# A change to a kernel

A Trainium2 kernel in Tile for eight cores. Each change is traced through the code before it is run; then its result is given, and at the end why.

## The inputs

From the reference program:

~~~python
D_MODEL = 1024
BATCH = 1
SEQ = 1024
DEPTH = 1
GRID_W = 64
CTX_LEN = 256
ATT_HEADS = 16
ATT_KV_HEADS = 4
ATT_HEAD_DIM = 64
ATT_GROUP = ATT_HEADS // ATT_KV_HEADS
WINDOW = 128
ATT_BLOCK = 128
ROPE_BASE = 10000.0
ATT_SCALE = ATT_HEAD_DIM ** -0.5
ML_HEADS = 4
ML_QK_DIM = 128
ML_V_DIM = 256
ML_CHUNK = 128
D_FF = 2816
CONV_W = 3
EPS = 1e-6
NEG_INF = -1e30
ATT_Q_W = ATT_HEADS * ATT_HEAD_DIM
ATT_KV_W = ATT_KV_HEADS * ATT_HEAD_DIM
ML_QK_W = ML_HEADS * ML_QK_DIM
ML_V_W = ML_HEADS * ML_V_DIM
ML_GATE_W = 2 * 2 * ML_HEADS
IN_SPLITS = (ATT_Q_W, ATT_KV_W, ATT_KV_W, ML_QK_W, ML_QK_W, ML_V_W, ML_V_W, ML_GATE_W, D_MODEL, D_MODEL)
IN_W = ATT_Q_W + 2 * ATT_KV_W + 2 * ML_QK_W + 2 * ML_V_W + ML_GATE_W + 2 * D_MODEL
kernel_name = "hybrid_mlstm_swa_dit_layer"
_drawn_inputs = setup_float32
def setup_float32(seed: int = 0) -> dict:
    key = jax.random.key(0)
    ks = jax.random.split(key, 24)
    f32 = jnp.float32
    def nrm(k, shape, scale):
        return jax.random.normal(k, shape, f32) * scale
    gate_offset = jnp.array([0.0, 3.0], f32).reshape(1, 1, 2, 1)
    return {
        "x": nrm(ks[0], (BATCH, SEQ, D_MODEL), 1.0),
        "c": nrm(ks[1], (BATCH, D_MODEL), 1.0),
        "ctx": nrm(ks[2], (BATCH, CTX_LEN, D_MODEL), 1.0),
        "c_ctx": nrm(ks[3], (D_MODEL,), 1.0),
        "w_mod": nrm(ks[4], (DEPTH, D_MODEL, 6 * D_MODEL), 0.5 * D_MODEL ** -0.5),
        "b_mod": nrm(ks[5], (DEPTH, 6 * D_MODEL), 0.02),
        "norm1_w": 1.0 + nrm(ks[6], (DEPTH, D_MODEL), 0.02),
        "w_in": nrm(ks[7], (DEPTH, D_MODEL, IN_W), D_MODEL ** -0.5),
        "q_norm_w": 1.0 + nrm(ks[8], (DEPTH, ATT_HEAD_DIM), 0.02),
        "k_norm_w": 1.0 + nrm(ks[9], (DEPTH, ATT_HEAD_DIM), 0.02),
        "attn_sink": nrm(ks[10], (DEPTH, ATT_HEADS), 0.5),
        "ml_gate_b": gate_offset + nrm(ks[11], (DEPTH, 2, 2, ML_HEADS), 0.3),
        "ml_norm_w": 1.0 + nrm(ks[12], (DEPTH, ML_V_W), 0.02),
        "w_branch_att": nrm(ks[13], (DEPTH, ATT_Q_W, D_MODEL), ATT_Q_W ** -0.5),
        "w_branch_ml": nrm(ks[14], (DEPTH, ML_V_W, D_MODEL), ML_V_W ** -0.5),
        "w_out": nrm(ks[15], (DEPTH, D_MODEL, D_MODEL), D_MODEL ** -0.5),
        "norm2_w": 1.0 + nrm(ks[16], (DEPTH, D_MODEL), 0.02),
        "w_up": nrm(ks[17], (DEPTH, D_MODEL, 2 * D_FF), D_MODEL ** -0.5),
        "conv_w": nrm(ks[18], (DEPTH, CONV_W, 2 * D_FF), CONV_W ** -0.5),
        "conv_b": nrm(ks[19], (DEPTH, 2 * D_FF), 0.02),
        "w_down": nrm(ks[20], (DEPTH, D_FF, D_MODEL), D_FF ** -0.5),
    }
def setup_float32(seed=0):
    import zlib
    import numpy as np
    out = dict(_drawn_inputs(seed))
    spreads = {}
    factors = {'ctx': 4.151,
     'b_mod': 2.872,
     'norm1_w': 8.0,
     'q_norm_w': 8.0,
     'k_norm_w': 8.0,
     'attn_sink': 8.0,
     'ml_norm_w': 33.067,
     'norm2_w': 8.0,
     'conv_b': 8.0}
    for name, (base, spread) in spreads.items():
        noise = np.random.default_rng([zlib.crc32(name.encode()), seed]).standard_normal(out[name].shape)
        drawn = base * np.exp(spread * noise) if base else spread * noise
        out[name] = jnp.asarray(drawn.astype(out[name].dtype))
    for name, factor in factors.items():
        out[name] = (out[name] * factor).astype(out[name].dtype)
    return out
def setup_inputs():
    return {k: jnp.asarray(v).astype(jnp.bfloat16) for k, v in setup_float32(0).items()}
~~~

## The kernel

This version passes the check below.

~~~python
import numpy as np
import ml_dtypes
from concourse import mybir, bass
BF = mybir.dt.bfloat16
FP = mybir.dt.float16
F32 = mybir.dt.float32
A = mybir.ActivationFunctionType
O = mybir.AluOpType
X = mybir.AxisListType.X
RG = [list(range(8))]
EPS = 1e-6
KS = 1.0 / 16.0
CORES = ("core_a", "core_b", "hbm")
def input_shard_spec():
    return {
        "ctx": (None, CORES, None),
        "attn_sink": (None, CORES),
        "ml_gate_b": (None, None, None, ("core_a", "core_b")),
        "ml_norm_w": (None, CORES),
    }
def _consts():
    eye = np.eye(128, dtype=np.float32)
    blk = np.zeros((128, 128), np.float32)
    blk[:64, :64] = 1.0
    blk[64:, 64:] = 1.0
    perm = np.zeros((128, 128), np.float32)
    for m in range(128):
        if m % 64 < 32:
            perm[m + 32, m] = -1.0
        else:
            perm[m - 32, m] = 1.0
    tok = np.arange(1024)
    inv = 10000.0 ** (-np.arange(16, dtype=np.float32) / 16.0)
    ang = np.concatenate([(tok // 64)[:, None] * inv, (tok % 64)[:, None] * inv], axis=1).astype(np.float32)
    idx = np.arange(128) % 32
    cos = np.cos(ang).T[idx]
    sin = np.sin(ang).T[idx]
    c16 = np.concatenate([blk / 64.0, perm, cos, sin], axis=1).astype(np.float16)
    q = np.arange(128)[:, None]
    k = np.arange(128)[None, :]
    NEG = -1e30
    mL = np.where(k >= q, 0.0, NEG)
    mR = np.where(k <= q, 0.0, NEG)
    cbf = np.concatenate([eye, mL, mR, mL.T, mR.T], axis=1).astype(ml_dtypes.bfloat16)
    pre = np.zeros((128, 42), np.float32)
    pen = np.full((128, 42), NEG, np.float32)
    fo = list(range(10))
    bo = [1, 0] + list(range(9, 1, -1))
    for base, order in ((0, fo), (32, bo)):
        for a in range(10):
            for b in range(a):
                pre[base + order[b], base + order[a]] = 1.0
                pen[base + order[a], base + order[b]] = 0.0
    s = np.arange(128)[:, None]
    t = np.arange(128)[None, :]
    capf = np.where(s <= t, 0.0, NEG)
    capb = np.where(s >= t, 0.0, NEG)
    cf = np.concatenate([eye, pre, pen, capf, capb], axis=1).astype(np.float32)
    return c16, cbf, cf
def kernel(tc, ins, outs):
    nc = tc.nc
    V, S, T, G, SP = nc.vector, nc.scalar, nc.tensor, nc.gpsimd, nc.sync
    pid = SP.partition_id()
    out = outs[0][0]
    n16, nbf, nf = _consts()
    d16 = nc.inline_tensor(n16)
    dbf = nc.inline_tensor(nbf)
    df = nc.inline_tensor(nf)
    def act(o, i, f, **kw):
        return S.activation(o, i, f, **kw)
    w_mod = ins["w_mod"][0].rearrange("(k p) (g n) -> p k g n", p=128, g=6)
    w_in = ins["w_in"][0].rearrange("(k p) n -> p k n", p=128)
    with tc.sbuf_pool(name="pers", bufs=1) as pers, tc.psum_pool(name="ps", bufs=1) as pp:
        def ps(shape, dt=F32, tag="mm", bufs=2):
            return pp.tile(shape, dt, name="ps_" + tag, tag=tag, bufs=bufs)
        def ps2(shape=(128, 2, 512)):
            return pp.tile(list(shape), F32, name="ps_S", tag="S", bufs=2)
        precm = tc.sbuf_pool(name="pre", bufs=1)
        prep = precm.__enter__()
        p1cm = tc.sbuf_pool(name="ph1", bufs=1)
        p1 = p1cm.__enter__()
        p0cm = tc.sbuf_pool(name="ph0", bufs=1, side="right")
        p0 = p0cm.__enter__()
        c16 = p1.tile([128, n16.shape[1]], FP, name="c16")
        cbf = pers.tile([128, nbf.shape[1]], BF, name="cbf")
        idb_t = pers.tile([128, 128], BF, name="idb_t")
        idh_t = p1.tile([128, 128], FP, name="idh_t")
        cf = p1.tile([128, nf.shape[1]], F32, name="cf")
        rowA = p0.tile([32, 128], BF, name="rowA")
        rowB = p0.tile([128, 128], BF, name="rowB")
        rowC = p0.tile([56, 128], BF, name="rowC")
        xo = pers.tile([128, 1024], BF, name="xo")
        xc = p0.tile([32, 1024], BF, name="xc", tag="sq1")
        wm0 = [p0.tile([128, 8, 128], BF, name=f"wm0{g}", tag=("Wga", "Wgm")[g]) for g in range(2)]
        wm1 = [p0.tile([128, 8, 128], BF, name=f"wm1{g}", tag=f"wm1{g % 2}") for g in range(4)]
        hp = pid // 2
        def wt_(nm, n):
            return p0.tile([128, 8, n], BF, name=nm)
        def wl(dst, n, off):
            SP.dma_start(out=dst, in_=w_in[:, :, bass.ds(off, n)])
        xin = ins["x"][0]
        SP.dma_start(out=rowA[0:8, :], in_=ins["c"][0].rearrange("(k p) -> k p", p=128))
        S.dma_start(out=idb_t[:], in_=dbf[:, 0:128])
        S.dma_start(out=rowA[8:16, :], in_=ins["c_ctx"].rearrange("(k p) -> k p", p=128))
        for g in (0, 1):
            SP.dma_start(out=wm0[g][:], in_=w_mod[:, :, g, bass.ds(pid * 128, 128)])
        S.dma_start(out=xo[:], in_=xin[bass.ds(S.partition_id() * 128, 128), :])
        SP.dma_start(out=rowA[24:30, :], in_=ins["b_mod"][0].rearrange("(g n) -> g n", g=6)[:, bass.ds(pid * 128, 128)])
        S.dma_start(out=rowA[16:24, :], in_=ins["norm1_w"][0].rearrange("(k p) -> k p", p=128))
        SP.dma_start(out=rowA[30:31, :], in_=ins["ml_norm_w"][:, :])
        S.dma_start(out=xc[:], in_=ins["ctx"][0])
        wvg = wt_("wvg", 196)
        wg16 = wt_("wg16", 16)
        Wk, Wq, Wmk, Wmq, Wmo, Wga, Wgm = wt_("Wk", 64), wt_("Wq", 128), wt_("Wmk", 128), wt_("Wmq", 128), wt_("Wmo", 128), wt_("Wga", 128), wt_("Wgm", 128)
        wl(wvg[:, :, 0:64], 64, 1280 + hp * 64)
        wl(wvg[:, :, 64:192], 128, 2560 + pid * 128)
        SP.dma_start(out=wg16[:], in_=w_in[:, :, 4608:4624])
        sk = pers.tile([128, 2], BF, name="sk")
        gb = pers.tile([128, 4], BF, name="gb")
        idb = idb_t[:]
        mLb, mRb, mLT, mRT = (cbf[:, 128 * i:128 * i + 128] for i in range(1, 5))
        idh = idh_t[:]
        V.tensor_copy(idh, idb)
        blk = c16[:, 0:128]
        prm = c16[:, 128:256]
        cos, sin = c16[:, 256:1280], c16[:, 1280:2304]
        idf = cf[:, 0:128]
        pre = cf[0:42, 128:170]
        pen = cf[0:42, 170:212]
        capf, capb = cf[:, 212:340], cf[:, 340:468]
        def gate(dst, src):
            G.tensor_copy(dst, src)
        pA = ps([128, 32], BF, "tr", 1)
        T.transpose(pA[:, 0:31], rowA[0:31, :], idb[0:31, 0:31])
        th = pers.tile([128, 16], F32, name="th")
        act(th[:], pA[:, 0:16], A.Tanh, scale=0.5)
        pr = pers.tile([128, 32], F32, name="pr")
        V.tensor_copy(pr[:, 0:31], pA[:, 0:31])
        sc = pers.tile([128, 2, 8], FP, name="sc")
        V.scalar_tensor_tensor(sc[:].rearrange("p a k -> p (a k)"), th[:], 1.0, pr[:, 0:16], O.add, O.mult)
        me = pers.tile([128, 2, 2], F32, name="me")
        pm = ps([128, 2, 2], F32, "tr", 1)
        for g in (0, 1):
            for k in range(8):
                T.matmul(pm[:, g, :], lhsT=wm0[g][:, k, :], rhs=sc[:, :, k], start=k == 0, stop=k == 7)
        for g in (0, 1):
            V.tensor_scalar(me[:, g, :], pm[:, g, :], 0.5, pr[:, 24 + g:25 + g], O.mult, O.add)
        mE = pers.tile([128, 8, 4], F32, name="mE")
        hs = [p0.tile([128, 4, 160], FP, name=f"hs{j}") for j in range(2)]
        hT = [p0.tile([128, 8, 4, 160], FP, name=f"hT{j}") for j in range(2)]
        c1 = tc.collective(replica_groups=RG, shared_outs=[mE[:], hT[0][:], hT[1][:]], sems=3)
        cc1 = c1.__enter__()
        def cast(cc, i, dst, src, pat, wait=True):
            inc = cc.remote_dma_broadcast_einops(dst, src, remote_sem=cc.sems[i], **pat)
            if wait:
                cc.wait_inc(cc.sems[i], inc, acquire=[dst])
            return inc
        cast(cc1, 0, mE[:], me[:].rearrange("p a b -> p (a b)"), dict(repeat="R p f -> S p R f"))
        for w_, n_, off_ in ((Wmk, 128, 2048 + hp * 128), (Wmq, 128, 1536 + hp * 128), (Wk, 64, 1024 + hp * 64), (Wq, 128, pid * 128)):
            gate(w_[0:1, 0, 0:1], me[0:1, 0, 0:1])
            wl(w_[:], n_, off_)
        aE = pers.tile([128, 8, 2], F32, name="aE")
        V.scalar_tensor_tensor(aE[:], mE[:, :, 2:4], 1.0, pr[:, 16:24].unsqueeze(2).to_broadcast([128, 8, 2]), O.add, O.mult)
        st = p0.tile([128, 4], F32, name="st")
        junk = p0.tile([128, 1024], BF, name="junk", tag="sq")
        junk2 = p0.tile([32, 1024], BF, name="junk2", tag="qf")
        eps = pers.tile([128, 1], F32, name="eps")
        V.memset(eps[:], EPS)
        act(junk[:], xo[:], A.Square, accum_out=st[:, 0:1])
        act(junk2[:], xc[:], A.Square, accum_out=st[0:32, 1:2])
        xn = p0.tile([128, 1024], FP, name="xn", tag="t1")
        xcn = p0.tile([32, 1024], FP, name="xcn", tag="t2")
        for c_, n, o_, s_ in ((0, 128, xn, xo), (1, 32, xcn, xc)):
            a_ = st[0:n, 2 + c_:3 + c_]
            act(a_, st[0:n, c_:c_ + 1], A.Abs_reciprocal_sqrt, scale=1.0 / 1024, bias=eps[0:n, :])
            V.tensor_scalar(o_[:], s_[:], a_, None, O.mult)
        for j in range(2):
            pt = ps([128, 4, 160], FP, ("tr", "ta")[j], 1)
            for kk in range(4):
                k = 4 * j + kk
                T.transpose(pt[:, kk, 0:128], xn[:, k * 128:k * 128 + 128], idh)
                T.transpose(pt[:, kk, 128:160], xcn[:, k * 128:k * 128 + 128], idh[0:32, 0:32])
            for kk in range(4):
                k = 4 * j + kk
                V.tensor_scalar(hs[j][:, kk, 0:128], pt[:, kk, 0:128], aE[:, k, 0:1], mE[:, k, 0:1], O.mult, O.add)
                act(hs[j][:, kk, 128:160], pt[:, kk, 128:160], A.Identity, scale=aE[:, k, 1:2], bias=mE[:, k, 1:2])
            inc = cast(cc1, 1 + j, hT[j][:], hs[j][:], dict(repeat="R p k t -> S p R k t"), False)
        for j in range(2):
            cc1.wait_inc(cc1.sems[1 + j], inc, acquire=[hT[j][:]])
        c1.__exit__(None, None, None)
        V.tensor_copy(wvg[:, :, 192:196].unsqueeze(3), wg16[:].rearrange("p k (g h) -> p k g h", h=4)[:, :, :, bass.ds(V.partition_id() // 2, 1)])
        z0 = hT[0][0:1, 0, 0, 0:1]
        gate(cf[0:1, 0:1], z0)
        SP.dma_start(out=cf[:], in_=df[:, :])
        gate(c16[0:1, 0:1], z0)
        SP.dma_start(out=c16[:], in_=d16[:, :])
        gate(cbf[0:1, 0:1], z0)
        SP.dma_start(out=cbf[:], in_=dbf[:, :])
        gate(sk[0:1, 0:1], z0)
        a = ins["attn_sink"][:, :]
        SP.dma_start(out=sk[:], in_=bass.AP(a.tensor, a.offset, [[0, 128], [1, 2]]))
        gate(gb[0:1, 0:1], z0)
        a = ins["ml_gate_b"][:, :, :, :]
        SP.dma_start(out=gb[:], in_=bass.AP(a.tensor, a.offset, [[0, 128], [1, 4]]))
        qkr = pers.tile([2, 128], BF, name="qkr")
        gate(qkr[0:1, 0:1], z0)
        for i, nm in enumerate(("q_norm_w", "k_norm_w")):
            for j in (0, 1):
                SP.dma_start(out=qkr[i:i + 1, 64 * j:64 * j + 64], in_=ins[nm][:, :])
        for w_, off_ in ((Wga, 4624), (Wgm, 5648), (Wmo, 3584)):
            gate(w_[0:1, 0, 0:1], z0)
            wl(w_[:], 128, off_ + pid * 128)
        for g in range(4):
            gate(wm1[g][0:1, 0, 0:1], z0)
            SP.dma_start(out=wm1[g][:], in_=w_mod[:, :, 2 + g, bass.ds(pid * 128, 128)])
        cw = ins["conv_w"][0].rearrange("j (m p) -> (j m) p", p=128)
        gate(rowB[0:1, 0:1], z0)
        SP.dma_start(out=rowB[:], in_=cw[0:128, :])
        gate(rowC[0:1, 0:1], z0)
        SP.dma_start(out=rowC[0:4, :], in_=cw[128:132, :])
        SP.dma_start(out=rowC[4:48, :], in_=ins["conv_b"][0].rearrange("(m p) -> m p", p=128))
        SP.dma_start(out=rowC[48:56, :], in_=ins["norm2_w"][0].rearrange("(m p) -> m p", p=128))
        xh = pers.tile([2, 1024], BF, name="xh")
        gate(xh[0:1, 0:1], z0)
        SP.dma_start(out=xh[0:1, :], in_=xin[bass.ds((pid * 128 + 1023) % 1024, 1), :])
        SP.dma_start(out=xh[1:2, :], in_=xin[bass.ds((pid * 128 + 128) % 1024, 1), :])
        z1 = hT[1][0:1, 0, 0, 0:1]
        wb_ = []
        for i, nm_ in enumerate(("w_branch_att", "w_branch_ml", "w_out")):
            w = prep.tile([128, 8, 1024], BF, name=nm_, tag=f"b{i}")
            gate(w[0:1, 0, 0:1], z1)
            SP.dma_start(out=w[:], in_=ins[nm_][0].rearrange("(k p) n -> p k n", p=128))
            wb_.append(w)
        wba, wbm, wo = wb_
        wup = ins["w_up"][0].rearrange("(k p) n -> p k n", p=128)
        wu = []
        def load_up(pool, c_, src):
            w = pool.tile([128, 8, 2, 256], BF, name=f"wu{c_}")
            if src is not None:
                gate(w[0:1, 0, 0, 0:1], src)
            for z in range(2):
                SP.dma_start(out=w[:, :, z, :], in_=wup[:, :, 2816 * z + 256 * c_:2816 * z + 256 * c_ + 256])
            wu.append(w)
        NPRE = 8
        def hx(k, n):
            return hT[k // 4][:, 4 * n:4 * n + 4, k % 4, 0:128]
        hC = p0.tile([128, 8, 8, 32], FP, name="hC")
        for j in range(2):
            for kk in range(4):
                (V if kk % 2 else G).tensor_copy(hC[:, 4 * j + kk], hT[j][:, :, kk, 128:160])
        def hc(k):
            return hC[:, k].rearrange("p r t -> p (r t)")
        def htl(k, j):
            if j < 2:
                return hC[:, k, 4 * j:4 * j + 4, :].rearrange("p r t -> p (r t)")
            return hT[k // 4][:, j - 2, k % 4, 0:128]
        mL = pers.tile([128, 8, 4], F32, name="mL")
        par = pers.tile([128, 186], F32, name="par")
        cvw = par[:, 0:132].rearrange("p (j m) -> p j m", j=3)
        cvb = par[:, 132:176]
        n2w = par[:, 176:184]
        qw8 = pers.tile([128, 1], F32, name="qw8")
        kw1 = par[0:64, 185:186]
        hw = pers.tile([128, 1], F32, name="hw")
        V.tensor_scalar(hw[:], pr[:, 30:31], 0.5, None, O.mult)
        def params():
            pB = ps([128, 256], BF, "tr", 1)
            T.transpose(pB[:, 184:186], qkr[:], idb[0:2, 0:2])
            V.tensor_copy(par[:, 184:186], pB[:, 184:186])
            V.tensor_scalar(qw8[:], par[:, 184:185], 0.125, None, O.mult)
        def params2():
            pB = ps([128, 256], BF, "tr", 1)
            T.transpose(pB[:, 0:128], rowB[:], idb)
            T.transpose(pB[:, 128:184], rowC[:], idb[0:56, 0:56])
            V.tensor_copy(par[:, 0:184], pB[:, 0:184])
        idf2 = pers.tile([128, 128], F32, name="idf2")
        V.tensor_copy(idf2[:], idf)
        def latemod():
            pm2 = ps([128, 4, 2], F32, "tr", 1)
            for g in range(4):
                for k in range(8):
                    T.matmul(pm2[:, g, :], lhsT=wm1[g][:, k, :], rhs=sc[:, :, k], start=k == 0, stop=k == 7)
            ml_ = pers.tile([128, 4], F32, name="ml_")
            V.scalar_tensor_tensor(ml_[:], pm2[:, :, 0], 0.5, pr[:, 26:30], O.mult, O.add)
            incs[5] = cast(cc2, 5, mL[:], ml_[:], dict(repeat="R p f -> S p R f"), False)
        send = p1.tile([128, 5, 1026], BF, name="send")
        G.memset(send[:, :, 0:1], 0.0)
        G.memset(send[:, :, 1025:1026], 0.0)
        gath = [pers.tile([128, 8, 130], BF, name=f"gath{i}") for i in range(5)]
        c2 = tc.collective(replica_groups=RG, shared_outs=[g[:] for g in gath] + [mL[:]], sems=6)
        cc2 = c2.__enter__()
        incs = {}
        def a2a(types):
            for i in types:
                b = send[:, i, :]
                win = bass.AP(b.tensor, b.offset, [list(b.ap[0]), [128, 8], [1, 130]])
                incs[i] = cast(cc2, i, gath[i][:], win, dict(rearrange="R p S f -> S p R f"), False)
        def proj(p, w, m):
            for n in range(2):
                for k in range(8):
                    T.matmul(p[0:m, n, :].rearrange("p (a b) -> p a b", a=4), lhsT=w[:, k, 0:m], rhs=hx(k, n), start=k == 0, stop=k == 7)
        def gates_gen():
            for i, w in enumerate((Wga, Wgm, Wmo)):
                for n in range(2):
                    p = ps([128, 512])
                    for k in range(8):
                        T.matmul(p[:].rearrange("p (a b) -> p a b", a=4), lhsT=w[:, k, :], rhs=hx(k, n), start=k == 0, stop=k == 7)
                    t_ = p0.tile([128, 512], F32, name="tg", tag="tg", bufs=2)
                    act(t_[:], p[:], A.Tanh, scale=0.5)
                    h_ = 0.5 if i < 2 else hw[:]
                    (V if i == 2 else G).tensor_scalar(send[:, i, 1 + 512 * n:513 + 512 * n], t_[:], h_, h_, O.mult, O.add)
                    yield
            a2a((0, 1, 2))
            yield
            params2()
            yield
            latemod()
            yield
        qA = p1.tile([66, 2, 1024], FP, name="qA")
        kA = p1.tile([66, 1280], FP, name="kA")
        G.memset(kA[64:66, :], 1.0)
        def norm_all():
            items = ((Wq, 128, qw8[:], False), (Wk, 64, kw1, False), (Wk, 64, kw1, True))
            sqs, qfs = [], []
            for i, (w, m, wgt, ctx) in enumerate(items):
                n_ = 256 if ctx else 1024
                p = ps2()
                if ctx:
                    for k in range(8):
                        T.matmul(p[0:m, 0, 0:256], lhsT=w[:, k, 0:m], rhs=hc(k), start=k == 0, stop=k == 7)
                else:
                    proj(p, w, m)
                pf = p[:].rearrange("p a b -> p (a b)")
                sq = p0.tile([128, n_], FP, name=f"sq{i}", tag="sq" if i == 0 else f"sq{i}")
                act(sq[0:m, :], pf[0:m, 0:n_], A.Square)
                qf = p0.tile([128, n_], FP, name=f"qf{i}", tag="qf" if i == 0 else f"qf{i}")
                V.tensor_scalar(qf[0:m, :], pf[0:m, 0:n_], wgt, None, O.mult)
                sqs.append(sq)
                qfs.append(qf)
                yield
            for i, (w, m, wgt, ctx) in enumerate(items):
                n_ = 256 if ctx else 1024
                sq, qf = sqs[i], qfs[i]
                def mm(l, src):
                    q2 = ps2()
                    for a_ in range(0, n_, 512):
                        b_ = min(n_, a_ + 512)
                        T.matmul(q2[0:m, a_ // 512, 0:b_ - a_], lhsT=l[0:m, 0:m], rhs=src[0:m, a_:b_], start=True, stop=True)
                    return q2[:].rearrange("p a b -> p (a b)")
                p2 = mm(blk, sq)
                rs = p0.tile([128, 1024], F32, name="rs")
                act(rs[0:m, 0:n_], p2[0:m, 0:n_], A.Abs_reciprocal_sqrt, bias=eps[0:m, :])
                if not ctx:
                    p3 = mm(prm, qf)
                    t1 = p0.tile([128, 1024], FP, name="t1")
                    t2 = p0.tile([128, 1024], FP, name="t2")
                    V.tensor_tensor(t1[0:m, :], qf[0:m, :], cos[0:m, :], O.mult)
                    V.tensor_tensor(t2[0:m, :], p3[0:m, :], sin[0:m, :], O.mult)
                    V.tensor_tensor(t1[0:m, :], t1[0:m, :], t2[0:m, :], O.add)
                    qf = t1
                yield
                if i == 0:
                    for h in range(2):
                        V.tensor_tensor(qA[0:64, h, :], qf[64 * h:64 * h + 64, :], rs[64 * h:64 * h + 64, :], O.mult)
                else:
                    V.tensor_tensor(kA[0:64, 1024:1280] if ctx else kA[0:64, 0:1024], qf[0:64, 0:n_], rs[0:64, 0:n_], O.mult)
                yield
        skf = p1.tile([128, 2], F32, name="skf")
        nmx = p1.tile([128, 8, 2], F32, name="nmx")
        es = p1.tile([128, 8, 2], F32, name="es")
        hl = p1.tile([128, 8, 2, 2], FP, name="hl")
        def smax(b, h):
            lo_, hi_ = max(b - 1, 0), min(b + 1, 7)
            nk = (hi_ - lo_ + 1) * 128
            half = (nk + 256) // 2
            k0 = lo_ * 128
            pss = ps2()
            ql = qA[0:64, h, 128 * b:128 * b + 128]
            lm, rm = lo_ < b, hi_ > b
            T.matmul(pss[:, 0, 0:half], lhsT=ql, rhs=kA[0:64, k0:k0 + half], start=True, stop=False)
            if lm:
                T.matmul(pss[:, 0, 0:128], lhsT=idb, rhs=mLb, start=False, stop=not rm)
            if nk == 384:
                T.matmul(pss[:, 0, 256:320], lhsT=idb, rhs=mRb[:, 0:64], start=False, stop=True)
                T.matmul(pss[:, 1, 0:64], lhsT=ql, rhs=kA[0:64, k0 + 320:k0 + 384], start=True, stop=False)
                T.matmul(pss[:, 1, 0:64], lhsT=idb, rhs=mRb[:, 64:128], start=False, stop=True)
                T.matmul(pss[:, 1, 64:320], lhsT=ql, rhs=kA[0:64, 1024:1280], start=True, stop=True)
            else:
                if rm:
                    T.matmul(pss[:, 0, 128:256], lhsT=idb, rhs=mRb, start=False, stop=True)
                T.matmul(pss[:, 1, 0:256], lhsT=ql, rhs=kA[0:64, 1024:1280], start=True, stop=True)
            V.tensor_reduce(nmx[:, b, h:h + 1], pss[:, :, 0:half], mybir.AxisListType.XY, O.max)
        def maxrows(b0):
            s_ = slice(b0, b0 + 4)
            skb = skf[:].unsqueeze(1).to_broadcast([128, 4, 2])
            V.tensor_tensor(nmx[:, s_], nmx[:, s_], skb, O.max)
            V.tensor_tensor(es[:, s_], skb, nmx[:, s_], O.subtract)
            act(es[:, s_], es[:, s_], A.Exp)
            V.tensor_scalar(hl[:, s_, :, 0], nmx[:, s_], -1.0, None, O.mult)
            V.scalar_tensor_tensor(hl[:, s_, :, 1], nmx[:, s_], -1.0, hl[:, s_, :, 0], O.mult, O.subtract)
            pt = ps([128, 2, 4, 128], FP, "ta", 1)
            for h in range(2):
                for b in range(4):
                    T.transpose(pt[64:66, h, b, :], hl[:, b0 + b, h, :], idh)
            act(qA[64:66, :, 128 * b0:128 * b0 + 512], pt[64:66].rearrange("p h b t -> p h (b t)"), A.Copy)
        def block(b):
            lo_, hi_ = max(b - 1, 0), min(b + 1, 7)
            tiles = [(128 * t_, t_ + 2, (mLT if t_ < b else mRT if t_ > b else None)) for t_ in range(lo_, hi_ + 1)]
            tiles += [(1024, 0, None), (1152, 1, None)]
            PT = p1.tile([128, 2, 5, 128], FP, name="PT", bufs=2)
            nt = len(tiles)
            for h in range(2):
                pT = ps2([128, 8, 128])
                for i, (ko, _, msk) in enumerate(tiles):
                    T.matmul(pT[:, i, :], lhsT=kA[:, ko:ko + 128], rhs=qA[:, h, 128 * b:128 * b + 128], start=True, stop=msk is None)
                    if msk is not None:
                        T.matmul(pT[:, i, :], lhsT=idb, rhs=msk, start=False, stop=True)
                act(PT[:, h, 0:nt], pT[:, 0:nt], A.Exp)
                yield
            pav = ps([128, 2, 65], F32, "ta", 1)
            for h in range(2):
                for i, (_, vj, _) in enumerate(tiles):
                    T.matmul(pav[:, h, :], lhsT=PT[:, h, i, :], rhs=vx[:, vj, :], start=i == 0, stop=i == nt - 1)
            dn = p1.tile([128, 2], F32, name="dna", bufs=2)
            V.tensor_tensor(dn[:], pav[:, :, 64], es[:, b], O.add)
            V.reciprocal(dn[:], dn[:])
            ao = p1.tile([128, 2, 64], BF, name="ao", bufs=2)
            V.tensor_tensor(ao[:], pav[:, :, 0:64], dn[:].unsqueeze(2).to_broadcast([128, 2, 64]), O.mult)
            yield
            pt = ps([128, 128], BF, "ta", 1)
            T.transpose(pt[:], ao[:].rearrange("p h d -> p (h d)"), idb)
            act(send[:, 3, 1 + 128 * b:129 + 128 * b], pt[:], A.Copy)
            yield
        def att1_gen():
            params()
            yield from norm_all()
        def att_gen():
            V.tensor_copy(skf[:], sk[:])
            for b in range(4):
                for h in range(2):
                    smax(b, h)
                    yield
            maxrows(0)
            for b in range(4):
                for h in range(2):
                    smax(b + 4, h)
                    yield
                yield from block(b)
            maxrows(4)
            yield
            for b in range(4, 8):
                yield from block(b)
            a2a((3,))
        vx = p1.tile([128, 10, 65], FP, name="vx")
        mvx = p1.tile([128, 10, 129], FP, name="mvx")
        gc = p1.tile([128, 10, 4], F32, name="gc")
        G.memset(vx[:, :, 64:65], 1.0)
        G.memset(mvx[:, :, 128:129], 1.0)
        for j2 in range(5):
            p = ps2()
            for i in range(2):
                for k in range(8):
                    T.matmul(p[:, i, 0:196], lhsT=htl(k, 2 * j2 + i), rhs=wvg[:, k, :], start=k == 0, stop=k == 7)
            s_ = slice(2 * j2, 2 * j2 + 2)
            act(vx[:, s_, 0:64], p[:, :, 0:64], A.Copy)
            V.tensor_copy(mvx[:, s_, 0:128], p[:, :, 64:192])
            V.tensor_tensor(gc[:, s_, :], p[:, :, 192:196], gb[:].unsqueeze(1).to_broadcast([128, 2, 4]), O.add)
        mq = p1.tile([128, 1024], FP, name="mq")
        mk = p1.tile([128, 1280], FP, name="mk")
        KSC = (128.0 ** -0.5) * KS
        p = ps([128, 512])
        for k in range(8):
            T.matmul(p[:, 0:256], lhsT=Wmk[:, k, :], rhs=hc(k), start=k == 0, stop=k == 7)
        act(mk[:, 0:256], p[:, 0:256], A.Copy, scale=KSC)
        for w, dst, scl in ((Wmk, mk[:, 256:1280], KSC), (Wmq, mq[:], 1.0)):
            p = ps2()
            proj(p, w, 128)
            act(dst, p[:].rearrange("p a b -> p (a b)"), A.Copy, scale=scl)
        def ml_gen():
            gi = p1.tile([128, 2, 42], F32, name="gi")
            V.memset(gi[:], 0.0)
            for d in range(2):
                V.tensor_copy(gi[:, :, 32 * d:32 * d + 10], gc[:, :, 2 * d:2 * d + 2].rearrange("p j g -> p g j"))
            pg = ps([42, 2, 128], F32, "tr", 1)
            for g in range(2):
                T.transpose(pg[:, g, :], gi[:, g, :], idf)
            gr = p1.tile([42, 2, 128], F32, name="gr")
            V.tensor_copy(gr[:], pg[:])
            yield
            ir, fr = gr[:, 0, :], gr[:, 1, :]
            yield
            lf = p1.tile([42, 128], F32, name="lf")
            act(lf[:], fr, A.Abs)
            act(lf[:], lf[:], A.Exp, scale=-1.0)
            act(lf[:], lf[:], A.Ln, bias=1.0)
            V.scalar_tensor_tensor(lf[:], fr, 0.0, lf[:], O.min, O.subtract)
            col = p1.tile([42, 8], F32, name="col")
            V.tensor_reduce(col[:, 0:1], lf[:], X, O.add)
            pc = ps([128, 64], F32, "tr", 1)
            T.matmul(pc[0:42, 0:1], lhsT=pre, rhs=col[:, 0:1], start=True, stop=True)
            V.tensor_copy(col[:, 1:2], pc[0:42, 0:1])
            yield
            one = p1.tile([42, 128], F32, name="one")
            V.memset(one[:], 1.0)
            Fr = p1.tile([42, 128], F32, name="Fr")
            Mr = p1.tile([42, 128], F32, name="Mr")
            g_ = p1.tile([42, 128], F32, name="g_")
            V.memset(Fr[:], 0.0)
            V.memset(Mr[:], 0.0)
            yield
            def rev(t_, lo_):
                b = t_[lo_:lo_ + 10, :]
                return bass.AP(b.tensor, b.offset + 127, [list(b.ap[0]), [-1, 128]])
            V.tensor_tensor_scan(Fr[0:10, :], one[0:10, :], lf[0:10, :], col[0:10, 1:2], O.mult, O.add)
            V.tensor_tensor_scan(rev(Fr, 32), rev(one, 32), rev(lf, 32), col[32:42, 1:2], O.mult, O.add)
            V.tensor_tensor(g_[:], ir, Fr[:], O.subtract)
            V.tensor_reduce(col[:, 2:3], g_[:], X, O.max)
            yield
            pc2 = ps([128, 64], F32, "tr", 1)
            T.matmul(pc2[0:42, 0:42], lhsT=col[:, 2:3].to_broadcast([42, 42]), rhs=idf[0:42, 0:42], start=True, stop=True)
            yield
            tmp = p1.tile([42, 42], F32, name="tmp")
            V.tensor_tensor(tmp[:], pc2[0:42, 0:42], pen, O.add)
            V.tensor_reduce(col[:, 3:4], tmp[:], X, O.max)
            V.tensor_scalar(col[:, 3:4], col[:, 3:4], 0.0, None, O.max)
            V.tensor_tensor(col[:, 4:5], col[:, 3:4], col[:, 2:3], O.max)
            V.tensor_tensor_scan(Mr[0:10, :], g_[0:10, :], g_[0:10, :], col[0:10, 3:4], O.max, O.max)
            V.tensor_tensor_scan(rev(Mr, 32), rev(g_, 32), rev(g_, 32), col[32:42, 3:4], O.max, O.max)
            V.tensor_tensor(col[:, 5:6], col[:, 3:4], col[:, 4:5], O.subtract)
            act(col[:, 5:6], col[:, 5:6], A.Exp)
            yield
            rw = p1.tile([42, 3, 128], F32, name="rw")
            V.tensor_scalar(rw[:, 0, :], g_[:], col[:, 3:4], None, O.subtract)
            V.tensor_scalar(rw[:, 1, :], g_[:], col[:, 4:5], None, O.subtract)
            act(rw[:, 1, :], rw[:, 1, :], A.Exp)
            V.tensor_tensor(rw[:, 2, :], Fr[:], Mr[:], O.add)
            act(rw[:, 2, :], rw[:, 2, :], A.Exp, scale=-1.0)
            nm = p1.tile([42, 128], F32, name="nm")
            V.tensor_scalar(nm[:], Mr[:], -1.0, col[:, 3:4], O.mult, O.add)
            nmh = p1.tile([42, 2, 128], FP, name="nmh")
            V.tensor_copy(nmh[:, 0, :], nm[:])
            V.tensor_tensor(nmh[:, 1, :], nm[:], nmh[:, 0, :], O.subtract)
            yield
            pcol = ps([128, 3, 42], F32, "tr", 1)
            for i in range(3):
                T.transpose(pcol[:, i, :], rw[:, i, :], idf[0:42, 0:42])
            cl = p1.tile([128, 4, 42], F32, name="cl")
            V.tensor_copy(cl[:, 0:2, :], pcol[:, 0:2, :])
            V.tensor_scalar(cl[:, 2, :], pcol[:, 2, :], KS, None, O.mult)
            yield
            pdc = ps([128, 64], F32, "tr", 1)
            T.matmul(pdc[:, 0:42], lhsT=col[:, 5:6].to_broadcast([42, 128]), rhs=idf[0:42, 0:42], start=True, stop=True)
            V.tensor_copy(cl[:, 3, :], pdc[:, 0:42])
            ktok = p1.tile([128, 2, 10, 128], FP, name="ktok")
            for j in range(10):
                yield
                pt = ps([128, 128], FP, "tr", 1)
                T.transpose(pt[:], mk[:, 128 * j:128 * j + 128], idh)
                for d in range(2):
                    if (d == 0 and j == 9) or (d == 1 and j == 2):
                        continue
                    w_ = cl[:, 1, 32 * d + j:32 * d + j + 1]
                    if d == 0:
                        V.tensor_scalar(ktok[:, d, j, :], pt[:], w_, None, O.mult)
                    else:
                        act(ktok[:, d, j, :], pt[:], A.Copy, scale=w_)
            Ch = p1.tile([128, 2, 10, 129], FP, name="Ch")
            Cm = [p1.tile([128, 129], F32, name=f"Cm{d}") for d in range(2)]
            orders = (list(range(10)), [1, 0] + list(range(9, 1, -1)))
            for i in range(9):
                yield
                for d in range(2):
                    j, nx = orders[d][i], orders[d][i + 1]
                    pu = ps([128, 512])
                    T.matmul(pu[:, 0:129], lhsT=ktok[:, d, j, :], rhs=mvx[:, j, :], start=True, stop=True)
                    if i == 0:
                        V.tensor_copy(Cm[d][:], pu[:, 0:129])
                    else:
                        V.scalar_tensor_tensor(Cm[d][:], Cm[d][:], cl[:, 3, 32 * d + j:32 * d + j + 1], pu[:, 0:129], O.mult, O.add)
                    if i >= 1:
                        G.tensor_copy(Ch[:, d, nx, :], Cm[d][:])
            Pm = p1.tile([128, 2, 8, 128], FP, name="Pm")
            qs = p1.tile([128, 2, 1024], FP, name="qs")
            for h2 in range(2):
                yield
                pS = ps([128, 4, 128])
                for i in range(4):
                    j = 4 * h2 + i
                    T.matmul(pS[:, i, :], lhsT=mk[:, 256 + 128 * j:384 + 128 * j], rhs=mq[:, 128 * j:128 * j + 128], start=True, stop=True)
                for d in range(2):
                    yield
                    pb = ps([128, 4, 128])
                    for i in range(4):
                        r_ = 32 * d + 2 + 4 * h2 + i
                        e_ = idh[0:42, r_:r_ + 1].to_broadcast([42, 128])
                        for z in range(2):
                            T.matmul(pb[:, i, :], lhsT=e_, rhs=nmh[:, z, :], start=z == 0, stop=z == 1)
                    wb = p1.tile([128, 512], FP, name="wb", bufs=2)
                    act(wb[:], pb[:].rearrange("p a b -> p (a b)"), A.Exp)
                    V.tensor_tensor(qs[:, d, 512 * h2:512 * h2 + 512], mq[:, 512 * h2:512 * h2 + 512], wb[:], O.mult)
                    D = p1.tile([128, 4, 128], F32, name="D")
                    for i in range(4):
                        r_ = 32 * d + 2 + 4 * h2 + i
                        V.scalar_tensor_tensor(D[:, i, :], pb[:, i, :], cl[:, 0, r_:r_ + 1], capf if d == 0 else capb, O.add, O.min)
                    act(D[:], D[:], A.Exp)
                    V.tensor_tensor(Pm[:, d, 4 * h2:4 * h2 + 4, :], pS[:], D[:], O.mult)
            for j4 in range(2):
                ho = p1.tile([128, 4, 2, 129], F32, name="ho")
                for i in range(4):
                    j = 4 * j4 + i
                    po = ps([128, 2, 129])
                    for d in range(2):
                        T.matmul(po[:, d, :], lhsT=Pm[:, d, j, :], rhs=mvx[:, j + 2, :], start=True, stop=False)
                        T.matmul(po[:, d, :], lhsT=qs[:, d, 128 * j:128 * j + 128], rhs=Ch[:, d, j + 2, :], start=False, stop=True)
                    act(ho[:, i], po[:], A.Copy)
                    yield
                dn = p1.tile([128, 4, 2], F32, name="dn", bufs=2)
                V.scalar_tensor_tensor(dn[:], ho[:, :, :, 128], -1.0, ho[:, :, :, 128], O.mult, O.max)
                for d in range(2):
                    c_ = 32 * d + 2 + 4 * j4
                    V.tensor_tensor(dn[:, :, d], dn[:, :, d], cl[:, 2, c_:c_ + 4], O.max)
                V.reciprocal(dn[:], dn[:])
                pt = ps([128, 4, 128], BF, "tr", 1)
                for i in range(4):
                    h1 = p1.tile([128, 128], F32, name="h1", bufs=2)
                    V.tensor_scalar(h1[:], ho[:, i, 0, 0:128], dn[:, i, 0:1], None, O.mult)
                    h2_ = p1.tile([128, 128], BF, name="h2_", bufs=2)
                    V.scalar_tensor_tensor(h2_[:], ho[:, i, 1, 0:128], dn[:, i, 1:2], h1[:], O.mult, O.add)
                    T.transpose(pt[:, i, :], h2_[:], idb)
                    yield
                act(send[:, 4, 1 + 512 * j4:513 + 512 * j4], pt[:].rearrange("p a b -> p (a b)"), A.Copy)
            a2a((4,))
        def drive(gens, until):
            gens = [[g, w, 0.0] for g, w in gens]
            for e in gens:
                if e[0] in run:
                    e[2] = run[e[0]]
            while any(e[0] in until for e in gens):
                x_ = min(gens, key=lambda e: e[2])
                x_[2] += x_[1]
                try:
                    next(x_[0])
                except StopIteration:
                    gens.remove(x_)
        run = {}
        gm_, g1_, g2_, g3_ = ml_gen(), att1_gen(), att_gen(), gates_gen()
        for _ in range(9):
            next(gm_)
        drive([(g1_, 1.0), (g3_, 1.0)], (g1_, g3_))
        p0cm.__exit__(None, None, None)
        pre2cm = tc.sbuf_pool(name="pre2", bufs=1, side="right")
        pre2 = pre2cm.__enter__()
        for c_ in range(NPRE):
            load_up(pre2, c_, None)
        drive([(gm_, 0.0), (g2_, 1.0)], (gm_, g2_))
        for i in (0, 1, 2, 5, 4, 3):
            cc2.wait_inc(cc2.sems[i], incs[i], acquire=[mL[:] if i == 5 else gath[i][:]])
        c2.__exit__(None, None, None)
        p1cm.__exit__(None, None, None)
        with tc.sbuf_pool(name="ph2", bufs=1) as p2:
            for c_ in range(NPRE, 11):
                load_up(p2, c_, None)
            NW = 130
            xT = p2.tile([128, 8, NW], F32, name="xT")
            pt = ps([128, 8, 128], BF, "tr", 1)
            for k in range(8):
                T.transpose(pt[:, k, :], xo[:, 128 * k:128 * k + 128], idb)
            V.tensor_copy(xT[:, :, 1:129], pt[:])
            pt = ps([128, 8, 2], BF, "tr", 1)
            for k in range(8):
                T.transpose(pt[:, k, :], xh[:, 128 * k:128 * k + 128], idb[0:2, 0:2])
            V.tensor_copy(xT[:, :, 0:1], pt[:, :, 0:1])
            V.tensor_copy(xT[:, :, 129:130], pt[:, :, 1:2])
            gaW, gmW, moW, atW, htW = (g[:] for g in gath)
            sq2 = p2.tile([128, 8, NW], BF, name="sq2")
            V.tensor_tensor(sq2[:], htW, htW, O.mult)
            rr = p2.tile([128, 4, NW], F32, name="rr")
            oneb = p2.tile([128, 128], BF, name="oneb")
            V.memset(oneb[:], 1.0)
            for hh in range(2):
                p = ps([128, 2, NW])
                for q_ in range(2):
                    for z in range(2):
                        T.matmul(p[:, q_, :], lhsT=oneb[:], rhs=sq2[:, 4 * hh + 2 * q_ + z, :], start=z == 0, stop=z == 1)
                act(rr[:, 2 * hh:2 * hh + 2, :], p[:], A.Abs_reciprocal_sqrt, scale=1.0 / 256, bias=eps[:])
            hn = p2.tile([128, 8, NW], BF, name="hn")
            for z in range(2):
                V.tensor_tensor(hn[:, z::2, :], htW[:, z::2, :], rr[:], O.mult)
            V.tensor_tensor(hn[:], hn[:], moW, O.mult)
            yT = p2.tile([128, 8, NW], BF, name="yT")
            for m in range(8):
                pa = ps([128, 2, NW])
                for i, (w, src) in enumerate(((wba, atW), (wbm, hn[:]))):
                    for k in range(8):
                        T.matmul(pa[:, i, :], lhsT=w[:, k, 128 * m:128 * m + 128], rhs=src[:, k, :], start=k == 0, stop=k == 7)
                y1 = p2.tile([128, NW], F32, name="y1", bufs=2)
                y2 = p2.tile([128, NW], F32, name="y2", bufs=2)
                V.tensor_tensor(y1[:], pa[:, 0, :], gaW[:, m, :], O.mult)
                V.tensor_tensor(y2[:], pa[:, 1, :], gmW[:, m, :], O.mult)
                G.tensor_tensor(yT[:, m, :], y1[:], y2[:], O.add)
            xm = p2.tile([128, 8, NW], F32, name="xm")
            sq3 = p2.tile([128, 8, NW], BF, name="sq3")
            pn = ps([128, NW], F32, "tr", 1)
            for m in range(8):
                p = ps([128, NW])
                for k in range(8):
                    T.matmul(p[:], lhsT=wo[:, k, 128 * m:128 * m + 128], rhs=yT[:, k, :], start=k == 0, stop=k == 7)
                V.scalar_tensor_tensor(xm[:, m, :], p[:], mL[:, m, 0:1], xT[:, m, :], O.mult, O.add)
                act(sq3[:, m, :], xm[:, m, :], A.Square)
            for m in range(8):
                T.matmul(pn[:], lhsT=oneb[:], rhs=sq3[:, m, :], start=m == 0, stop=m == 7)
            r2 = p2.tile([128, NW], F32, name="r2")
            act(r2[:], pn[:], A.Abs_reciprocal_sqrt, scale=1.0 / 1024, bias=eps[:])
            a2 = p2.tile([128, 8], F32, name="a2")
            V.scalar_tensor_tensor(a2[:], mL[:, :, 2], 1.0, n2w, O.add, O.mult)
            h2T = p2.tile([128, 8, NW], BF, name="h2T")
            for m in range(8):
                hm = p2.tile([128, NW], F32, name="hm", bufs=3)
                V.scalar_tensor_tensor(hm[:], xm[:, m, :], a2[:, m:m + 1], r2[:], O.mult, O.mult)
                act(h2T[:, m, :], hm[:], A.Identity, bias=mL[:, m, 1:2])
            pidv = V.partition_id()
            with tc.If(pidv == 0):
                V.memset(h2T[:, :, 0:1], 0.0)
            with tc.If(pidv == 7):
                V.memset(h2T[:, :, 129:130], 0.0)
            aT = p2.tile([128, 22, 128], BF, name="aT")
            wd = []
            wdv = ins["w_down"][0].rearrange("(k p) n -> p k n", p=128)
            for i in range(3):
                w = prep.tile([128, 8, 1024], BF, name=f"wd{i}", tag=f"b{i}")
                n_ = 8 if i < 2 else 6
                SP.dma_start(out=w[:, 0:n_, :], in_=wdv[:, 8 * i:8 * i + n_, :])
                wd.append(w)
            xt = p2.tile([128, 8, 128], F32, name="xt")
            g2r = p2.tile([128, 8, 128], F32, name="g2r")
            for c_ in range(11):
                if c_ == 5:
                    for i in range(2):
                        p = ps([128, 4, 128])
                        for m in range(4):
                            T.matmul(p[:, m, :], lhsT=mL[:, 4 * i + m, 3:4].to_broadcast([128, 128]), rhs=idf2[:], start=True, stop=True)
                        V.tensor_copy(g2r[:, 4 * i:4 * i + 4, :], p[:])
                    for i in range(2):
                        p = ps([128, 4, 128])
                        for m in range(4):
                            T.transpose(p[:, m, :], xm[:, 4 * i + m, 1:129], idf2[:])
                        V.tensor_copy(xt[:, 4 * i:4 * i + 4, :], p[:])
                wt = wu[c_]
                pu = ps2()
                u = p2.tile([128, 2, 2, NW], FP, name="u", bufs=2)
                for z in range(2):
                    for q_ in range(2):
                        for k in range(8):
                            T.matmul(pu[:, z, NW * q_:NW * q_ + NW], lhsT=wt[:, k, z, 128 * q_:128 * q_ + 128], rhs=h2T[:, k, :], start=k == 0, stop=k == 7)
                    act(u[:, z].rearrange("p a b -> p (a b)"), pu[:, z, 0:2 * NW], A.Copy)
                cv = [p2.tile([128, 2, 2, 128], FP, name=f"cv{j}", bufs=2) for j in range(3)]
                for z in range(2):
                    for q_ in range(2):
                        mi = 22 * z + 2 * c_ + q_
                        act(cv[1][:, z, q_, :], pu[:, z, NW * q_ + 1:NW * q_ + 129], A.Identity, scale=cvw[:, 1, mi:mi + 1], bias=cvb[:, mi:mi + 1])
                        V.tensor_scalar(cv[0][:, z, q_, :], u[:, z, q_, 0:128], cvw[:, 0, mi:mi + 1], None, O.mult)
                        V.tensor_scalar(cv[2][:, z, q_, :], u[:, z, q_, 2:130], cvw[:, 2, mi:mi + 1], None, O.mult)
                G.tensor_tensor(cv[0][:], cv[0][:], cv[2][:], O.add)
                V.tensor_tensor(cv[1][:], cv[1][:], cv[0][:], O.add)
                sl = p2.tile([128, 2, 128], FP, name="sl", bufs=2)
                act(sl[:], cv[1][:, 1], A.Silu)
                V.tensor_tensor(aT[:, 2 * c_:2 * c_ + 2, :], sl[:], cv[1][:, 0], O.mult)
            fin = p2.tile([128, 4, 256], BF, name="fin")
            allo = [pre2.tile([128, 8, 512], BF, name=f"allo{i}", tag=f"wu{i}") for i in range(2)]
            c3 = tc.collective(replica_groups=RG, shared_outs=[a_[:] for a_ in allo], sems=2)
            cc3 = c3.__enter__()
            xt4 = xt[:].rearrange("p a b -> p (a b)").rearrange("p (q f) -> p q f", q=4)
            g24 = g2r[:].rearrange("p a b -> p (a b)").rearrange("p (q f) -> p q f", q=4)
            for q in range(4):
                p = ps([128, 256])
                for k in range(22):
                    T.matmul(p[:], lhsT=aT[:, k, :], rhs=wd[k // 8][:, k % 8, 256 * q:256 * q + 256], start=k == 0, stop=k == 21)
                ft = p2.tile([128, 256], F32, name="ft", bufs=2)
                V.tensor_tensor(ft[:], p[:], g24[:, q], O.mult)
                V.tensor_tensor(fin[:, q], ft[:], xt4[:, q], O.add)
                if q % 2:
                    incs[q // 2] = cast(cc3, q // 2, allo[q // 2][:], fin[:, q - 1:q + 1].rearrange("p q f -> p (q f)"), dict(repeat="R p f -> S p R f"), False)
            for h in range(2):
                cc3.wait_inc(cc3.sems[h], incs[h], acquire=[allo[h][:]])
                SP.dma_start(out=out.rearrange("(r p) f -> p r f", p=128)[:, :, 512 * h:512 * h + 512], in_=allo[h][:])
            c3.__exit__(None, None, None)
        pre2cm.__exit__(None, None, None)
        precm.__exit__(None, None, None)
~~~

## The check

Each version is built for the chip and then run in the instruction-level simulator with its race detector on. The run must end, and the outputs must be finite and agree with the reference within bounds. A version can fail by a data race, a semaphore race, a deadlock, NaN or inf, wrong values, a read of memory that it has not written, or a refusal by the build. The simulator fills memory that was never written with NaN and refuses most reads of bytes that still belong to an earlier tile. Tile gives a tile its slot at its first write; tiles of one tag take their slots in the order in which the code first writes them, while other ready work may be reordered; a deadlock over slots is found when the kernel is built.

## Change 1, to the kernel above

~~~diff
--- before.py
+++ after.py
@@ -1,6 +1,7 @@
 import numpy as np
 import ml_dtypes
 from concourse import mybir, bass
+from concourse.libnrt import PhysicalAddress, get_dma_mask_from_physical, logical_to_physical_core_id
 BF = mybir.dt.bfloat16
 FP = mybir.dt.float16
 F32 = mybir.dt.float32
@@ -769,6 +770,16 @@
             allo = [pre2.tile([128, 8, 512], BF, name=f"allo{i}", tag=f"wu{i}") for i in range(2)]
             c3 = tc.collective(replica_groups=RG, shared_outs=[a_[:] for a_ in allo], sems=2)
             cc3 = c3.__enter__()
+            def to_first(h):
+                src = fin[:, 2 * h:2 * h + 2].rearrange("p q f -> p (q f)")
+                for arm in tc.SwitchCoreId([mybir.EngineType.Pool], n=128):
+                    rank = arm.logical % 8
+                    dst = PhysicalAddress.from_phys(logical_to_physical_core_id(arm.logical - rank))
+                    mask = get_dma_mask_from_physical(arm.pa.phys, dst.phys)
+                    cc3.remote_dma(allo[h][:, rank, :], src, remote_sem=cc3.sems[h], pid=dst.pnc, routing_id=dst.rid, dma_engine_mask=mask)
+                    if rank == 0:
+                        total = sum(bin(get_dma_mask_from_physical(logical_to_physical_core_id(arm.logical + r), dst.phys)).count("1") for r in range(8))
+                        cc3.wait_inc(cc3.sems[h], total, acquire=[allo[h][:]])
             xt4 = xt[:].rearrange("p a b -> p (a b)").rearrange("p (q f) -> p q f", q=4)
             g24 = g2r[:].rearrange("p a b -> p (a b)").rearrange("p (q f) -> p q f", q=4)
             for q in range(4):
@@ -779,9 +790,8 @@
                 V.tensor_tensor(ft[:], p[:], g24[:, q], O.mult)
                 V.tensor_tensor(fin[:, q], ft[:], xt4[:, q], O.add)
                 if q % 2:
-                    incs[q // 2] = cast(cc3, q // 2, allo[q // 2][:], fin[:, q - 1:q + 1].rearrange("p q f -> p (q f)"), dict(repeat="R p f -> S p R f"), False)
+                    to_first(q // 2)
             for h in range(2):
-                cc3.wait_inc(cc3.sems[h], incs[h], acquire=[allo[h][:]])
                 SP.dma_start(out=out.rearrange("(r p) f -> p r f", p=128)[:, :, 512 * h:512 * h + 512], in_=allo[h][:])
             c3.__exit__(None, None, None)
         pre2cm.__exit__(None, None, None)
~~~

### Trace

1. Hunks, in order.
 - Import hunk: adds `PhysicalAddress`, `get_dma_mask_from_physical`, `logical_to_physical_core_id`. No buffers.
 - `to_first(h)`: source `fin[:, 2h:2h+2]`, destination `allo[h][:, rank, :]`, semaphore `cc3.sems[h]`, a `SwitchCoreId` on the Pool engine with `n=128` arms, and a `wait_inc` inside the arms with `rank == 0` only.
 - Loop hunk: the broadcast `cast(cc3, q // 2, ...)` becomes `to_first(q // 2)`. `incs[0]` and `incs[1]` are no longer rewritten.
 - Output hunk: `cc3.wait_inc(cc3.sems[h], incs[h], acquire=[allo[h][:]])` is removed. `SP.dma_start(out=..., in_=allo[h][:])` stays and is unguarded.

2. Source shapes. `fin` is [128, 4, 256] BF. For q = 0 nothing is sent. For q = 1, `to_first(0)` takes `fin[:, 0:2]`, which flattens to [128, 512]. For q = 3, `to_first(1)` takes `fin[:, 2:4]`. The old slice at q = 1 was `fin[:, 0:2]` and at q = 3 `fin[:, 2:4]`, so the sources are the same. `V.tensor_tensor(fin[:, q], ...)` writes both halves before each call. Nothing rewrites `fin` later. Source side is sound.

3. Destination shape. `allo[h]` is [128, 8, 512]; `allo[h][:, rank, :]` is [128, 512], with rank in 0..7, inside the tile. Both sides are SBUF and bf16, so no cast and no PSUM operand arises. Slot r holds token block r, which matches `out.rearrange("(r p) f -> p r f", p=128)`. On the first core the layout is right.

4. Target core. `arm.logical - rank` with `rank = arm.logical % 8` gives logical 0 for arms 0..7, 8 for arms 8..15, and so on. In an eight-core run placed on cores 0..7, arms 0 to 7 run, and every one names core 0 as destination. Core 3 writes `allo[h][:, 3, :]` of core 0; core 7 writes `[:, 7, :]` of core 0; core 0 writes its own `[:, 0, :]`. No send in this code has any other core as target.

5. Semaphore count on core 0. Question: can the wait pass before all eight slices land? Each sender uses `mask = get_dma_mask_from_physical(arm.pa.phys, dst.phys)`, and the waiter sums the bit counts of the masks for r = 0..7 against the same destination. If each engine of a mask posts one increment, the total equals all increments, so the wait needs every sender. The Trainium skill describes the semaphore as counting participating DMA engines, which agrees with this form; the exact increment of `remote_dma` is not in the printed lines. Halves use separate semaphores, `sems[0]` and `sems[1]`, so the second half cannot fill the first count. Nothing in sight makes the count wrong.

6. Hang on core 0. The wait sits after core 0's own send, inside its arm. For h = 0 core 0's Pool blocks until seven others reach q = 1; those others wait for nothing from core 0 at that point, apart from the readiness handling of the collective, whose code is not printed. After that core 0 goes to h = 1. There is no visible cycle.

7. Pool neighbours. The last Pool work before is `G.tensor_tensor(cv[0][:], ...)` of c_ = 10, and nothing on Pool in the q loop feeds V or T. A blocked Pool queue delays no compute of q = 2 and 3.

8. Removed waits. The deleted line waited on every core for the data of all eight ranks and acquired `allo[h][:]` before SP read it. What now orders the read? On core 0 the `wait_inc` in the rank 0 arm, with `acquire=[allo[h][:]]`, precedes the output DMA through Tile's dependency on `allo[h]`. On cores 1..7 the executed arm has `if rank == 0` false at trace time, so it holds a send and no wait.

9. What do cores 1..7 read? Who writes their local `allo[h]`? Listing the writers: `to_first` writes core 0 only (step 4); the broadcast, which with `repeat="R p f -> S p R f"` filled every receiver, is gone; there is no memset of `allo`. So on core 1, for example, none of the 8 × 512 columns is written. Yet `SP.dma_start(out=out.rearrange(...)[:, :, 512*h:512*h+512], in_=allo[h][:])` is outside any `tc.If`, so core 1 executes it over the whole tile.

10. What lies in those bytes? `allo{i}` has `tag=f"wu{i}"` in `pre2`. `wu0` is [128, 8, 2, 256] BF, 8192 bytes per partition; `allo0` is 8 × 512 × 2 = 8192 bytes. With bufs=1 the tile takes exactly the slot of `wu0`, loaded by `load_up` with up-projection weights and last read by the c_ = 0 matmuls. The same holds for `allo1` and `wu1`. On cores 1..7 the output DMA thus reads a whole tile of bytes whose last writer was the earlier tile. The simulator refuses such a read.

11. Could that be hidden? It might be asked whether `shared_outs=[a_[:] for a_ in allo]` or the named destination counts as a write. The listing in `shared_outs` can satisfy a build-time tracker, so the build can accept the read; neither it nor the named destination moves bytes into cores 1..7. Even if only the first core's output is compared, the DMA still runs on the other seven. If the stale read were tolerated, `out` there would hold w_up weights, finite and wrong.

12. Other build risks. The `SwitchCoreId` arms carry 128 copies on Pool, and `remote_dma` takes `pid`, `routing_id` and a mask; their builder checks are not printed, so no refusal can be derived. SBUF use does not grow. The collective's exit code is also not printed.

13. Weighing. The gather to core 0 looks consistent in layout and count. The certain fault, on every schedule, is the unguarded output DMA on cores 1..7, reading `allo0` first, never received there and still holding `wu0`. Wrong values on those cores come second, if the read were allowed; a builder refusal stays speculative. The version is expected to fail with a read of an earlier tile's data.

Verdict before the run: it reads memory that it has not written, or goes out of bounds (chance of passing: 17 in 100).

### Result

The version read memory that it had not written, or went out of bounds.

~~~text
concourse.bass_interp.WorkerFailure: Worker process crashed during simulation: 5 (exit code 1)
Worker 5 raised RuntimeError: Attempt to read data for sbuf tensor allo0_2560 (id: 276) accessed memory that's potentially conflicting with
- wu0_765 (line 239, id: 110)
~~~

## Trying a fix

Steps 9 and 10 found it: worker 5 reads `allo0_2560` (id 276), never received there, over the bytes of `wu0_765` (line 239, id 110). Only the first core is sent the slices, so only it may run the output DMA; both halves need this guard.

~~~diff
--- before.py
+++ after.py
@@ -793,5 +793,6 @@
                     to_first(q // 2)
             for h in range(2):
-                SP.dma_start(out=out.rearrange("(r p) f -> p r f", p=128)[:, :, 512 * h:512 * h + 512], in_=allo[h][:])
+                with tc.If(pid == 0):
+                    SP.dma_start(out=out.rearrange("(r p) f -> p r f", p=128)[:, :, 512 * h:512 * h + 512], in_=allo[h][:])
             c3.__exit__(None, None, None)
         pre2cm.__exit__(None, None, None)
~~~

Cores 1 to 7 no longer read `allo[0]` or `allo[1]`. On core 0 each DMA still follows the count announced in the rank 0 arm. What remains open is whether the check wants `out` from every core, whether the summed mask bits equal the increments sent, and whether the store inside the `tc.If` keeps its wait. The gather was built for the first core, so a pass is likelier than not. Chance of passing: 77 in 100.

The patched version passed the check.

The pass confirms that `out` stored on core 0 alone satisfies this check, and that in the simulator the summed mask bits match the increments sent; the patched version was not run on a chip. The patch cures the fault, since the reads without received data are gone, and both halves are guarded. It gives up scheduling freedom: each store is now its own conditional unit, which cannot interleave with outside instructions.

## Why change 1 failed

The deciding rule, that bytes still belonging to an earlier tile may not be read, is the checker's. Before the change the broadcast filled `allo[h]` on every receiver, and its `wait_inc` with `acquire=` ordered the store behind that. On a chip (not run) cores 1 to 7 would store w_up weights into their `out`; whether that `out` is shared or compared is not printed, so harm there is unclear.

The trace in hindsight. Steps 9 and 10 decided it. Step 6 is false in "core 0's Pool blocks until seven others reach q = 1": by default `wait_inc` executes nothing and holds no engine; later accesses to `allo[h]` wait. Step 7's "A blocked Pool queue" rests on the same error; the conclusion that no cycle is visible stands. Step 11's "satisfy a build-time tracker" was a guess, though the build did accept the read. Step 5's doubt about the increment of `remote_dma`, and the builder doubt in step 12, are settled for the simulator by the patched version, which keeps `to_first`. The wrong values that step 13 puts second cannot arise there, because cores 1 to 7 no longer store.

To carry over. When a broadcast to all cores becomes a send to one core, list for every other core who still writes the receive buffer, and check that each remaining read of it runs only on a core where the bytes it reads have been written.
